# A change to a kernel

A Trainium2 kernel in Tile. Each change is traced through the code before it is run; then its result is given, and at the end why.

## The inputs

From the reference program:

~~~python
D_MODEL = 2048
BATCH = 1
SEQ = 256
DEPTH = 2
N_A = DEPTH // 2
N_B = DEPTH - N_A
MIX_W = D_MODEL
MEM_HEADS = 4
MEM_HEAD_DIM = 128
MEM_W = MEM_HEADS * MEM_HEAD_DIM
CHUNK = 128
G_HEADS = 12
G_DIM = 128
G_W = G_HEADS * G_DIM
MLA_HEADS = 12
NOPE_DIM = 128
ROPE_DIM = 64
V_DIM = 128
Q_RANK = 512
KV_RANK = 512
Q_BLOCK = 128
ROPE_THETA = 10000.0
D_FF = 5632
CONV_W = 3
EPS = 1e-6
kernel_name = "yoco_gmlp_mla_memxattn_convffn"
_drawn_inputs = setup_inputs
def setup_inputs(seed: int = 0) -> dict:
    key = jax.random.key(seed)
    ks = jax.random.split(key, 26)
    def nrm(k, shape, scale):
        return jax.random.normal(k, shape, jnp.float32) * scale
    def gain(k, shape):
        return 1.0 + 0.05 * jax.random.normal(k, shape, jnp.float32)
    D = D_MODEL
    return {
        "x": nrm(ks[0], (BATCH, SEQ, D), 1.0),
        "mem": nrm(ks[1], (BATCH, 256, D), 1.0),
        "positions": (jnp.arange(SEQ, dtype=jnp.int32)[None, :]
                      + jax.random.randint(ks[2], (BATCH, 1), 0, 1024, dtype=jnp.int32)),
        "g_mix": gain(ks[3], (DEPTH, D)),
        "g_ffn": gain(ks[4], (DEPTH, D)),
        "g_final": gain(ks[5], (D,)),
        "w_in_a": nrm(ks[6], (N_A, D, 2 * G_W + MEM_W), D ** -0.5),
        "g_v": gain(ks[7], (N_A, G_W)),
        "w_sp": nrm(ks[8], (N_A, G_HEADS, CHUNK, CHUNK), CHUNK ** -0.5),
        "b_sp": 1.0 + 0.1 * jax.random.normal(ks[9], (N_A, G_HEADS, CHUNK), jnp.float32),
        "g_kv": gain(ks[10], (D,)),
        "w_kv_a": nrm(ks[11], (D, KV_RANK + ROPE_DIM), D ** -0.5),
        "g_kv_lat": gain(ks[12], (KV_RANK,)),
        "w_in_b": nrm(ks[13], (N_B, D, Q_RANK + MEM_W), D ** -0.5),
        "g_q_lat": gain(ks[14], (N_B, Q_RANK)),
        "w_uq": nrm(ks[15], (N_B, Q_RANK, MLA_HEADS * (NOPE_DIM + ROPE_DIM)), Q_RANK ** -0.5),
        "w_uk": nrm(ks[16], (N_B, KV_RANK, MLA_HEADS, NOPE_DIM), KV_RANK ** -0.5),
        "w_uv": nrm(ks[17], (N_B, KV_RANK, MLA_HEADS, V_DIM), KV_RANK ** -0.5),
        "g_mem": gain(ks[18], (DEPTH, D)),
        "w_mem_kv": nrm(ks[19], (DEPTH, D, 2 * MEM_W), D ** -0.5),
        "w_out": nrm(ks[20], (DEPTH, MIX_W, D), MIX_W ** -0.5),
        "w_ffn_up": nrm(ks[21], (DEPTH, D, 2 * D_FF), D ** -0.5),
        "conv_w": nrm(ks[22], (DEPTH, CONV_W, 2 * D_FF), CONV_W ** -0.5),
        "conv_b": nrm(ks[23], (DEPTH, 2 * D_FF), 0.01),
        "w_ffn_down": nrm(ks[24], (DEPTH, D_FF, D), D_FF ** -0.5),
    }
def setup_inputs(seed=0):
    import zlib
    import numpy as np
    out = dict(_drawn_inputs(seed))
    spreads = {}
    factors = {'g_v': 3.061,
     'g_kv': 5.241,
     'g_kv_lat': 5.228,
     'g_q_lat': 8.0,
     'g_mem': 8.0,
     'conv_b': 6.249}
    for name, (base, spread) in spreads.items():
        noise = np.random.default_rng([zlib.crc32(name.encode()), seed]).standard_normal(out[name].shape)
        drawn = base * np.exp(spread * noise) if base else spread * noise
        out[name] = __import__('jax').numpy.asarray(drawn.astype(out[name].dtype))
    for name, factor in factors.items():
        out[name] = (out[name] * factor).astype(out[name].dtype)
    return out
~~~

## The kernel

This version passes the check below. Parts that the changes do not touch are left out, as marked.

~~~python
import math
from contextlib import ExitStack, nullcontext
import concourse.bass as bass
import concourse.tile as tile
from concourse import mybir
from concourse.masks import make_identity
F32 = mybir.dt.float32
F32R = mybir.dt.float32r
I32 = mybir.dt.int32
BF16 = mybir.dt.bfloat16
AF = mybir.ActivationFunctionType
ALU = mybir.AluOpType
AX = mybir.AxisListType
P = 128
D = 2048
S = 256
NB = D // P
GH = 12
GW = GH * 128
MH = 4
MW = 512
FF = 5632
FB = FF // P
QR = 512
KR = 512
ROPE = 64
HALF = ROPE // 2
THETA = 10000.0
EPS = 1e-6
FF_GROUPS = (4, 4, 3)
PLACE = 19
WARM = 10
def exact_pieces(value, bits, count):
    pieces, rest = [], value
    for _ in range(count):
        e = math.floor(math.log2(rest)) if rest > 0 else 0
        q = 2.0 ** (e - bits + 1)
        p = math.floor(rest / q) * q
        pieces.append(p)
        rest -= p
        if rest <= 0:
            break
    return pieces
def two_pi_pieces(scale, bits, count):
    from fractions import Fraction
    digits = Fraction(
# ... lines 47 to 61 left out
class Pending(list):
    def some(self):
        for f in self.pop(0) if self else ():
            f()
    def ask(self, steps, counts):
        for n in counts:
            self.append(steps[:n])
            steps = steps[n:]
        assert not steps
class Turn:
    def __init__(self, nc, p, small, n):
        self.nc, self.p, self.n = nc, p, n
        self.small = small.rearrange("p (b n c) -> p b n c", b=4, c=32)
    def squares(self, first, count):
        src = self.p[:, first * P : (first + count) * P].rearrange("p (n b c) -> p n b c", n=count, b=4)
        self.nc.vector.transpose(self.small[:, :, first : first + count, :].rearrange("p b n c -> p n b c"), src)
    def place(self, q, b):
        lanes = lambda i: slice(32 * i, 32 * i + 32)
        out = self.p[lanes(b)].rearrange("p (n q c) -> p n q c", n=self.n, q=4)[:, :, q, :]
        self.nc.sync.dma_start(out=out, in_=self.small[lanes(q), b])
    def places(self):
        return [lambda q=q, b=b: self.place(q, b) for q in range(4) for b in range(4)]
class Kernel:
    def __init__(self, ctx, tc, t, out):
        self.tc, self.nc, self.t, self.out = tc, tc.nc, t, out
        self.ctx = ctx
        self.n = 0
        self.pending = Pending()
        pool = lambda name, bufs=1, **k: ctx.enter_context(tc.tile_pool(name=name, bufs=bufs, **k))
        self.cp = pool("cp")
        self.wp = pool("wp")
        self.ap = pool("ap")
        self.ps = pool("ps", 8, space=bass.MemoryType.PSUM)
    def uid(self, s):
        self.n += 1
        return f"{s}_{self.n}"
    def psum(self, dt=F32):
        return self.ps.tile([P, 512], dt, tag="ps", name=self.uid("ps"))
    def tmp(self, pool, shape, tag, bufs=2, dt=F32):
        return pool.tile(shape, dt, tag=tag, name=self.uid(tag), bufs=bufs)
    def chunk(self, src, nk, ncol, gains=None, twice=False, place=PLACE):
        nc, n = self.nc, nk * ncol
        raw = self.wp.tile([P, 1024], F32, tag="raw", name=self.uid("raw"), bufs=4)
        hi = self.wp.tile([P, 1088], F32R, tag="whi", name=self.uid("whi"), bufs=4)
        lo = self.wp.tile([P, 1088], F32R, tag="wlo", name=self.uid("wlo"), bufs=4)
        hi, lo = (x[:, place : place + 1024] for x in (hi, lo))
# ... lines 108 to 126 left out
    def both_halves(self, src, gain):
        nc = self.nc
        raw = self.wp.tile([P, 1024], F32, tag="raw", name=self.uid("raw"), bufs=4)
        hi = self.wp.tile([P, 1088], F32R, tag="whi", name=self.uid("whi"), bufs=4)
        lo = self.wp.tile([P, 1088], F32R, tag="wlo", name=self.uid("wlo"), bufs=4)
        raw = raw.rearrange("p (o c) -> p o c", o=2)
        hi, lo = (x[:, : 2 * (512 + PLACE)].rearrange("p (o c) -> p o c", o=2)[:, :, :512] for x in (hi, lo))
        src = src.rearrange("p k (o c) -> p (k o) c", o=2)
        def load(o, engine=nc.sync):
            engine.dma_start(out=raw[:, o], in_=src[:, o])
        def parts(o):
            nc.scalar.activation(hi[:, o], raw[:, o], AF.Copy, scale=gain)
            nc.vector.scalar_tensor_tensor(lo[:, o], raw[:, o], gain, hi[:, o].bitcast(F32), ALU.mult, ALU.subtract)
        return load, parts, hi, lo
    def rows(self, w, c0, ncol):
        v = w.rearrange("(k p) c -> p k c", p=P)
        return lambda k, nk: v[:, k : k + nk, c0 : c0 + ncol]
    def mm_fm(self, jobs):
        mm = self.nc.tensor.matmul
        for acc, wh, wl, x, first, last in jobs:
            mm(acc, wh, x[:, :S], start=first, stop=False)
            mm(acc, wh, x[:, S:], start=False, stop=False)
        for acc, wh, wl, x, first, last in jobs:
            mm(acc, wl, x[:, :S], start=False, stop=last)
    def gemm_fm(self, src, kbs, nblk, rhs, evict, nk=2, gain=None, hooks={}):
        banks = [self.psum() for _ in range(nblk // 2)]
        accs = [bank[:, i * S : (i + 1) * S] for bank in banks for i in range(2)]
        chunks = list(range(0, len(kbs), nk))
        for c0 in range(0, len(chunks), 2):
            jobs = []
            for c in chunks[c0 : c0 + 2]:
                g = None if gain is None else [gain(kbs[c + i]) for i in range(nk)]
                hi, lo = self.chunk(src(kbs[c], nk), nk, nblk * P, g)
                for b in range(nblk):
                    cols = slice(b * P, (b + 1) * P)
                    for i in range(nk):
                        kk = c + i
                        first = kk == 0 and b % 2 == 0
                        jobs.append((accs[b], hi[:, i, cols], lo[:, i, cols], rhs(kbs[kk]), first, kk == len(kbs) - 1 and b % 2 == 1))
            self.mm_fm(jobs)
            for c in range(c0, min(c0 + 2, len(chunks))):
                for f in hooks.get(c, ()):
                    f()
        for b, bank in enumerate(banks):
            evict(2 * b, bank.rearrange("p (b s) -> p b s", b=2))
    def mm_tm(self, acc, x, tb, wh, wl, first, last):
        mm = self.nc.tensor.matmul
        xh, xl = x[:, tb * P : (tb + 1) * P], x[:, S + tb * P : S + (tb + 1) * P]
        mm(acc, xh, wh, start=first, stop=False)
        mm(acc, xh, wl, start=False, stop=False)
        mm(acc, xl, wh, start=False, stop=last)
    def gemm_tm(self, src, nkb, ncol, lhs, evict, nk=2, gain=None, hooks={}, late=0):
# ... lines 179 to 181 left out
        ET = mybir.EngineType
        def half(c, tb, hi, lo):
            for i in range(nk):
                k = c * nk + i
                self.mm_tm(accs[tb][:, :ncol], lhs(k), tb, hi[:, i, :], lo[:, i, :], k == 0, k == nkb - 1)
        def columns(c, hi, lo, h):
            s = slice(h * S, (h + 1) * S)
            for i in range(nk):
                k = c * nk + i
                self.mm_tm(accs[1 + h][:, :S], lhs(k), 1, hi[:, i, s], lo[:, i, s], k == 0, k == nkb - 1)
        kept = []
        with order(ET.PE):
# ... lines 194 to 206 left out
            with order(ET.DVE, ET.Activation):
# ... lines 208 to 213 left out
                else:
                    for tb in range(2):
                        evict(tb, accs[tb])
    def scaled(self, out, acc, r):
        self.nc.vector.tensor_tensor(out, acc, r.rearrange("p (o s) -> p o s", o=1).to_broadcast([P, 2, S]), ALU.mult)
    def split(self, hl, x):
        nc = self.nc
        nc.scalar.activation(hl[:, :S], x, AF.Copy)
        nc.vector.tensor_tensor(hl[:, S:], x, hl[:, :S].bitcast(F32), ALU.subtract)
    def split_pair(self, hl, x):
        nc = self.nc
        nc.scalar.activation(hl[:, :, :S], x, AF.Copy)
        nc.vector.tensor_tensor(hl[:, :, S:], x, hl[:, :, :S].bitcast(F32), ALU.subtract)
    def split_gain(self, hl, x, g):
        nc = self.nc
        nc.scalar.activation(hl[:, :S], x, AF.Copy, scale=g)
        nc.vector.scalar_tensor_tensor(hl[:, S:], x, g, hl[:, :S].bitcast(F32), ALU.mult, ALU.subtract)
    def rstd(self, out, sums, n, pool, tag):
        nc = self.nc
        shape = list(out.shape)
        v = self.tmp(pool, shape, tag + "v", 1)
        r = self.tmp(pool, shape, tag + "r", 1)
        q = self.tmp(pool, shape, tag + "q", 1)
        nc.vector.tensor_scalar(v, sums, 1.0 / n, EPS, ALU.mult, ALU.add)
        nc.scalar.activation(r, v, AF.Sqrt)
        nc.vector.reciprocal(r, r)
        nc.vector.tensor_tensor(q, r, r, ALU.mult)
        nc.vector.scalar_tensor_tensor(q, q, -0.5, v, ALU.mult, ALU.mult)
        nc.vector.scalar_tensor_tensor(out, q, 1.5, r, ALU.add, ALU.mult)
    def rstd_bc(self, out, ssum, n):
        acc = self.psum()
        self.nc.tensor.matmul(acc[:, :S], self.ones, ssum, start=True, stop=True)
        self.rstd(out, acc[:, :S], n, self.cp, "rb")
    def square_add(self, ssum, x, first, pool):
        nc = self.nc
        q = self.tmp(pool, [P, 2, S], "sq", 2)
        nc.gpsimd.tensor_tensor(q, x, x, ALU.mult)
        if first:
            nc.gpsimd.tensor_tensor(ssum, q[:, 0, :], q[:, 1, :], ALU.add)
        else:
            for i in range(2):
                nc.gpsimd.tensor_tensor(ssum, ssum, q[:, i, :], ALU.add)
    def constants(self):
        nc, cp = self.nc, self.cp
        self.ones = cp.tile([P, P], F32, name="ones")
        nc.vector.memset(self.ones, 1.0)
        self.gT = cp.tile([P, NG], F32, name="gT")
# ... lines 261 to 264 left out
        self.cT = cp.tile([P, 2, 4, FB * 2], F32, name="cT")
        warm = self.psum()
        for i in range(WARM):
            nc.tensor.matmul(warm[:, :P], self.ones, self.ones, start=True, stop=True)
    def masks(self):
        nc, cp = self.nc, self.cp
        self.ident = cp.tile([P, P], F32, name="ident")
        make_identity(nc, self.ident)
        self.keep = cp.tile([P, P], F32, name="keep")
# ... lines 274 to 278 left out
        self.fold = cp.tile([P, P], F32, name="fold")
        for h in range(2):
            nc.vector.tensor_tensor(self.fold[:, h * ROPE : (h + 1) * ROPE], i2[:, 0, :], i2[:, 1, :], ALU.add)
        self.mask = cp.tile([P, 3 * P], F32, name="mask")
# ... lines 283 to 288 left out
    def columns(self):
        self.nc.sync.dma_start(out=self.gT, in_=self.t["gains"])
    def gain(self, name, k):
        c = self.g[name] + k
        return self.gT[:, c : c + 1]
    def rope_angles(self, rt):
        nc, t = self.nc, self.t
        pi = rt.tile([P, 2], I32, name="pos_i")
        nc.sync.dma_start(out=pi, in_=t["positions"])
        pos = rt.tile([P, 2], F32, name="pos")
        nc.vector.tensor_copy(pos, pi)
        inv = rt.tile([P, HALF], F32, name="inv")
        for i, v in enumerate(INV_FREQ):
            nc.gpsimd.memset(inv[:, i : i + 1], v)
        ang = rt.tile([P, 2, HALF], F32, name="ang")
        for a in range(2):
            nc.vector.tensor_scalar(ang[:, a, :], inv, pos[:, a : a + 1], None, ALU.mult)
        k = rt.tile([P, 2, HALF], F32, name="turns")
        magic = 12582912.0
        for scale, pieces in ((4096.0, two_pi_pieces(4096, 7, 9)), (1.0, two_pi_pieces(1, 10, 5))):
            nc.vector.tensor_scalar(k, ang, 1.0 / (2 * math.pi * scale), magic, ALU.mult, ALU.add)
            nc.vector.tensor_scalar(k, k, magic, None, ALU.subtract)
            for p in pieces:
                nc.vector.scalar_tensor_tensor(ang, k, -p, ang, ALU.mult, ALU.add)
        nc.vector.tensor_scalar(ang, ang, 3.1415925, -3.1415925, ALU.min, ALU.max)
        cos = rt.tile([P, 2, P], F32, name="cos")
        sin = rt.tile([P, 2, P], F32, name="sin")
        sn = rt.tile([P, 2, HALF], F32, name="sn")
        nc.scalar.activation(sn, ang, AF.Sin)
        nc.scalar.activation(k, ang, AF.Sin, scale=0.5)
        nc.vector.tensor_tensor(k, k, k, ALU.mult)
        for tb in range(2):
# ... lines 321 to 327 left out
    def rope_tables(self):
        nc, cp = self.nc, self.cp
        self.cosT = cp.tile([P, S], F32, name="cosT")
        self.sinT = cp.tile([P, S], F32, name="sinT")
        acc = self.psum()
        for i, x in enumerate(self.rope):
            for a in range(2):
                nc.tensor.transpose(acc[:, i * S + a * P : i * S + (a + 1) * P], x[:, a, :], self.ident)
        nc.vector.tensor_copy(self.cosT, acc[:, :S])
        nc.vector.tensor_copy(self.sinT, acc[:, S:])
    def squares(self, total, x, h, pool):
        nc = self.nc
        x = x[:, 4 * h : 4 * h + 4, :]
        if h == 0:
            nc.scalar.activation(total, x, AF.Square)
            return
        sq = self.tmp(pool, [P, 4, S], "sq4", 2)
        nc.scalar.activation(sq, x, AF.Square)
        nc.vector.tensor_tensor(total, total, sq, ALU.add)
    def both_sums(self, total, pool):
        nc = self.nc
        ssum = self.tmp(pool, [P, S], "ssum0", 2)
        nc.vector.tensor_tensor(total[:, 0:2], total[:, 0:2], total[:, 2:4], ALU.add)
        nc.vector.tensor_tensor(ssum, total[:, 0, :], total[:, 1, :], ALU.add)
        acc = self.psum()
        for tb in range(2):
            nc.tensor.matmul(acc[:, S + tb : S + tb + 1], ssum[:, tb * P : (tb + 1) * P], self.ones[:, 0:1], start=True, stop=True)
        return acc
    def column_rstd(self, acc, rt, pool):
        self.rstd(rt, acc[:, S : S + 2], D, self.cp, "rt")
        diag = self.tmp(pool, [P, 2, P], "diag", 2)
        for tb in range(2):
            self.nc.vector.tensor_scalar(diag[:, tb, :], self.ident, rt[:, tb : tb + 1], None, ALU.mult)
        return diag
    def row_rstd(self, acc, rb, diag):
        self.nc.tensor.matmul(acc[:, :S], self.ones, diag.rearrange("p a c -> p (a c)"), start=True, stop=True)
        self.nc.vector.tensor_copy(rb, acc[:, :S])
    def start(self):
        nc, t, tc = self.nc, self.t, self.tc
        self.x = self.ap.tile([P, NB, S], F32, name="xT")
        self.xhl = self.ap.tile([P, NB, 512], F32R, tag="xhl", name=self.uid("xhl"))
        mhl = self.ap.tile([P, NB, 512], F32R, tag="big", name=self.uid("memhl"))
        self.kT = [pool.tile([P, MH, S], F32, name=self.uid("kT")) for pool in (self.mk, self.cp)]
        self.mv = [pool.tile([P, 2, MW], F32, name=self.uid("mv")) for pool in (self.mk, self.cp)]
        self.rt = self.cp.tile([P, 2], F32, name="rt0")
        self.rb = self.tmp(self.cp, [P, S], "rbc", 2)
        with tc.tile_pool(name="st", bufs=1) as st:
            self.gp = st
            mT = st.tile([P, NB, S], F32, name="memT")
            mrt = st.tile([P, 2], F32, name="mrt")
            mrb = st.tile([P, S], F32, name="mrb")
            mparts = st.tile([P, 4, S], F32, name="mparts")
            xparts = st.tile([P, 4, S], F32, name="xparts")
            def mem(k, n):
                nc.sync.dma_start(out=mT[:, k : k + n, :], in_=t["mem"][:, k : k + n, :])
            def load(h):
                k = slice(4 * h, 4 * h + 4)
                nc.sync.dma_start(out=self.x[:, k, :], in_=t["x"][:, k, :])
            def operand(h):
                for k in range(2 * h, 2 * h + 2):
                    self.split_gain(self.xhl[:, k, :], self.x[:, k, :], self.gain("g_mix", k))
            call = lambda f, *a: lambda: f(*a)
            sums = lambda x, parts, *hs: [call(self.squares, parts, x, h, st) for h in hs]
            kept = {}
            def ask(name, parts):
                kept[name] = self.both_sums(parts, st)
            def columns(name, rt):
                kept[name + "d"] = self.column_rstd(kept[name], rt, st)
            def rows(name, rb):
                self.row_rstd(kept[name], rb, kept[name + "d"])
            def ek(l, b, acc):
                self.scaled(self.kT[l][:, b : b + 2, :], acc, mrb)
            def ev(l, tb, acc):
                nc.scalar.activation(self.mv[l][:, tb, :], acc, AF.Copy, scale=mrt[:, tb : tb + 1])
            m = lambda k: mhl[:, k, :]
            w = t["w_mem_kv"]
            pair = lambda bank: bank.rearrange("p (b s) -> p b s", b=2)
            banks = [self.psum() for _ in range(4)]
            accs = [bank[:, i * S : (i + 1) * S] for bank in banks[:2] for i in range(2)]
            hooks = {
                3: sums(mT, mparts, 0), 7: sums(mT, mparts, 1), 8: [call(load, 0)], 10: [call(load, 1)],
                11: sums(mT, mparts, 2), 12: [call(load, 2)], 14: [call(load, 3)], 15: sums(mT, mparts, 3) + [call(ask, "m", mparts)],
            }
            pieces = {1: (1, 1), 2: (2, 2), 4: (4, 4), 8: (8, 4), 12: (12, 4)}
            mm = nc.tensor.matmul
            for k in range(NB):
                wload, parts, hi, lo = self.both_halves(self.rows(w[0], 0, 2 * MW)(k, 1), self.gain("g_mem", k))
                if k == 0:
                    wload(1, nc.scalar)
                    mem(0, 1)
                    self.columns()
                    wload(0)
                    self.split(mhl[:, 0, :], mT[:, 0, :])
                    parts(1)
                    parts(0)
                else:
                    if k in pieces:
# ... lines 425 to 430 left out
                    elif k % 2 == 0:
                        self.split_pair(mhl[:, k : k + 2, :], mT[:, k : k + 2, :])
                    for o in order:
                        parts(o)
                cols = lambda x, b: x[:, 1, b * P : (b + 1) * P]
                self.mm_fm([(accs[b], cols(hi, b), cols(lo, b), m(k), k == 0 and b % 2 == 0, k == NB - 1 and b % 2 == 1) for b in range(4)])
                for tb in range(2):
                    xh, xl = m(k)[:, tb * P : (tb + 1) * P], m(k)[:, S + tb * P : S + (tb + 1) * P]
                    mm(banks[2 + tb], xh, hi[:, 0], start=k == 0, stop=False)
                    mm(banks[2 + tb], xl, hi[:, 0], start=False, stop=False)
                for tb in range(2):
                    mm(banks[2 + tb], m(k)[:, tb * P : (tb + 1) * P], lo[:, 0], start=False, stop=k == NB - 1)
                for f in hooks.get(k, ()):
                    f()
            late = []
            hooks = (
                {
                    0: [self.masks, call(columns, "m", mrt)],
                    1: [call(rows, "m", mrb)],
                    2: [lambda: [ev(0, tb, banks[2 + tb]) for tb in range(2)], lambda: [ek(0, 2 * b, pair(banks[b])) for b in range(2)]],
                    **{3 + i: [call(operand, i)] for i in range(5)},
                },
                {
                    0: [lambda: [f() for f in late], call(operand, 5)], 1: [call(operand, 6)] + sums(self.x, xparts, 0), 2: [call(operand, 7)] + sums(self.x, xparts, 1),
                    3: sums(self.x, xparts, 2), 4: sums(self.x, xparts, 3), 5: [call(ask, "x", xparts)],
                    6: [lambda: nc.sync.dma_start(out=self.cT, in_=t["conv"]), call(columns, "x", self.rt)],
                    7: [call(rows, "x", self.rb)],
                },
            )
            g = lambda k: self.gain("g_mem", NB + k)
            self.gemm_fm(self.rows(w[1], MW, MW), list(range(NB)), MH, m, lambda b, acc: late.append(call(ek, 1, b, acc)), gain=g, hooks=hooks[0])
            self.gemm_tm(self.rows(w[1], 0, MW), NB, MW, m, lambda tb, acc: ev(1, tb, acc), gain=g, hooks=hooks[1])
    def memory_scores(self, l, h, q, pool, p):
        nc = self.nc
        acc = self.psum()
        for sb in range(2):
            nc.tensor.matmul(
                acc[:, sb * S : (sb + 1) * S], q[:, sb * P : (sb + 1) * P], self.kT[l][:, h, :], start=True, stop=True
            )
        scale = 128 ** -0.5
        mx = self.tmp(pool, [P, 2], "mx", 4)
        nc.vector.tensor_reduce(mx, acc.rearrange("p (a m) -> p a m", a=2), AX.X, ALU.max)
        nc.vector.tensor_scalar(mx, mx, -scale, None, ALU.mult)
        a4 = acc.rearrange("p (a m c) -> p a m c", a=2, m=2)
        den = self.tmp(pool, [P, 2], "den", 4)
        for sb in range(2):
            nc.scalar.activation(p[:, sb], a4[:, sb], AF.Exp, bias=mx[:, sb : sb + 1], scale=scale, accum_out=den[:, sb : sb + 1])
        nc.vector.reciprocal(den, den)
        for sb in range(2):
            nc.scalar.activation(p[:, sb], p[:, sb], AF.Copy, scale=den[:, sb : sb + 1])
    def memory_out(self, l, h, pT, hl):
        nc, v = self.nc, self.mv[l]
        o = self.psum()
        for mb in range(2):
            nc.tensor.matmul(o[:, :S], v[:, mb, h * P : (h + 1) * P], pT[:, mb * S : (mb + 1) * S], start=mb == 0, stop=mb == 1)
        self.split(hl[:, GH + h, :], o[:, :S])
    def add_residual(self, j, acc):
        x = self.x[:, j : j + 2, :]
        self.nc.vector.tensor_tensor(x, acc, x, ALU.add)
    def new_hl(self):
        self.xhl = self.ap.tile([P, NB, 512], F32R, tag="xhl", name=self.uid("xhl"))
        self.ssum = self.tmp(self.cp, [P, S], "ssum", 2)
    def next_operand(self, j, gain):
        x = self.x[:, j : j + 2, :]
        if gain is None:
            self.split_pair(self.xhl[:, j : j + 2, :], x)
        else:
            for i in range(2):
                self.split_gain(self.xhl[:, j + i, :], x[:, i, :], gain(j + i))
        self.square_add(self.ssum, x, j == 0, self.cp)
    def w_out(self, l, hl, order, hooks={}):
        self.new_hl()
        def group(g):
            def evict(b, acc):
                self.add_residual(4 * g + b, acc)
                self.next_operand(4 * g + b, lambda j: self.gain("g_ffn", l * NB + j))
            self.gemm_fm(self.rows(self.t["w_out"][l], g * 512, 512), order, 4, lambda k: hl[:, k, :], evict, hooks=hooks if g == 0 else {})
        for g in range(4):
            group(g)
    def ffn(self, l, after=None, to_tokens=None, tokens=None):
        nc, t = self.nc, self.t
        rb = self.tmp(self.cp, [P, S], "rbc", 2)
        xhl, ssum = self.xhl, self.ssum
        first = {3: [lambda: self.rstd_bc(rb, ssum, D)]}
        up, down = t["w_ffn_up"][l], t["w_ffn_down"][l]
        with self.tc.tile_pool(name=self.uid("ff"), bufs=1) as fp:
            g0 = 0
            for part, ng in enumerate(FF_GROUPS):
                h = self.ap.tile([P, NB, 512], F32R, tag="big", name=self.uid("h"))
                def conv(b, acc):
                    a = self.tmp(fp, [P, 2, S], "a", 2)
                    self.scaled(a, acc, rb)
                    c = self.tmp(fp, [P, 2, S], "c", 3)
                    for i in range(2):
                        w = lambda j: self.cT[:, l, j, b + i : b + i + 1]
                        nc.scalar.activation(c[:, i, :], a[:, i, :], AF.Identity, scale=w(2), bias=w(3))
                        for j in (1, 0):
                            o = c[:, i, 2 - j :]
                            nc.vector.scalar_tensor_tensor(o, a[:, i, : S - 2 + j], w(j), o, ALU.mult, ALU.add)
                    return c
                for g in range(g0, g0 + ng):
                    gate = self.tmp(fp, [P, 4, S], "gate", 2)
                    def eg(b, acc):
                        c = conv(4 * g + b, acc)
                        nc.scalar.activation(gate[:, b : b + 2, :], c, AF.Silu)
                    def ev(b, acc):
                        c = conv(FB + 4 * g + b, acc)
                        hv = self.tmp(fp, [P, 2, S], "hv", 2)
                        nc.vector.tensor_tensor(hv, gate[:, b : b + 2, :], c, ALU.mult)
                        j = 4 * (g - g0) + b
                        self.split_pair(h[:, j : j + 2, :], hv)
                    ks = list(range(NB))
                    extra = [to_tokens.get((g, i), {}) if to_tokens is not None else {} for i in range(2)]
# ... lines 544 to 556 left out
                    def ed(b, acc):
                        self.add_residual(4 * j + b, acc)
                        if last:
                            after(4 * j + b)
                    self.gemm_fm(src, list(range(4 * ng)), 4, lambda k: h[:, k, :], ed)
                g0 += ng
    def layer_a(self):
        nc, t, tc = self.nc, self.t, self.tc
        w, xhl, rt, rb = t["w_in_a"][0], self.xhl, self.rt, self.rb
        x = lambda k: xhl[:, k, :]
        ks = list(range(NB))
        with ExitStack() as ctx:
            la = ctx.enter_context(tc.tile_pool(name="la", bufs=1))
            vn = la.tile([P, 2, GW], F32, name="vn")
            vs = la.tile([P, 2, 3], F32, name="vs")
            zhooks = ({2: [lambda: self.rope_angles(la)]}, {4: [self.rope_tables]}, {})
            for c in range(3):
                def evz(tb, acc):
                    cols = slice(c * 512, (c + 1) * 512)
                    nc.scalar.activation(vn[:, tb, cols], acc, AF.Gelu, scale=rt[:, tb : tb + 1])
                    nc.scalar.activation(acc, vn[:, tb, cols], AF.Square, accum_out=vs[:, tb, c : c + 1])
                self.gemm_tm(self.rows(w, GW + c * 512, 512), NB, 512, x, evz, hooks=zhooks[c])
            vt = la.tile([P, 2], F32, name="vt")
            vr = la.tile([P, 2], F32, name="vr")
            nc.vector.tensor_reduce(vt, vs, AX.X, ALU.add)
            self.rstd(vr, vt, GW, self.cp, "rt")
            for tb in range(2):
                nc.vector.tensor_scalar(vn[:, tb, :], vn[:, tb, :], vr[:, tb : tb + 1], None, ALU.mult)
            qm = la.tile([P, MH, S], F32, name="qm")
            wT = la.tile([P, GH, P], F32, name="wT")
            bb = la.tile([P, GH, P], F32, name="bb")
            def spatial_weights():
                nc.sync.dma_start(out=bb, in_=t["b_sp"][0].rearrange("(o g) t -> o g t", o=1).to_broadcast([P, GH, P]))
                nc.sync.dma_start(out=wT, in_=t["w_sp"])
                for g in range(0, GH, 4):
                    mask = self.keep.rearrange("p (o t) -> p o t", o=1).to_broadcast([P, 4, P])
                    nc.vector.tensor_tensor(wT[:, g : g + 4, :], wT[:, g : g + 4, :], mask, ALU.mult)
            def gates(g0):
                for g in range(g0, g0 + 3):
                    acc = self.psum()
                    cols = slice(g * P, (g + 1) * P)
                    for n in range(2):
                        nc.tensor.matmul(acc[:, n * P : (n + 1) * P], vn[:, n, cols], wT[:, g, :], start=True, stop=True)
                    for n in range(2):
                        nc.vector.scalar_tensor_tensor(
                            vn[:, n, cols], acc[:, n * P : (n + 1) * P], self.gain("g_v", g), bb[:, g, :], ALU.mult, ALU.add
                        )
            def eq(b, acc):
                self.scaled(qm[:, b : b + 2, :], acc, rb)
            hooks = {1: [spatial_weights], **{4 + i: [lambda i=i: gates(3 * i)] for i in range(4)}}
            self.gemm_fm(self.rows(w, 2 * GW, MW), ks, MH, x, eq, hooks=hooks)
            hl = self.ap.tile([P, NB, 512], F32R, tag="big", name=self.uid("mainhl"))
            pm, small = (la.tile([P, MH * 512], F32, name=name) for name in ("pm", "small"))
            turned = Turn(nc, pm, small, 4 * MH)
            def scores(h):
                view = pm[:, 512 * h : 512 * (h + 1)].rearrange("p (m a c) -> p a m c", m=2, a=2)
                self.memory_scores(0, h, qm[:, h, :], la, view)
            def out(h):
                self.memory_out(0, h, pm[:, 512 * h : 512 * (h + 1)], hl)
            each = lambda f, *hs: [lambda h=h: f(h) for h in hs]
            mhooks = {2: each(scores, 0, 1), 4: each(scores, 2, 3) + [lambda: turned.squares(0, 8)]}, {0: [lambda: turned.squares(8, 8)]}, {5: each(out, *range(MH))}
            for c in range(3):
                def eu(b, acc):
                    g = 4 * c + b
                    u = self.tmp(la, [P, 2, S], "u", 2)
                    self.scaled(u, acc, rb)
                    nc.scalar.activation(u, u, AF.Gelu)
                    u4 = u.rearrange("p g (n t) -> p g n t", n=2)
                    v4 = vn[:, :, g * P : (g + 2) * P].rearrange("p n (g t) -> p g n t", g=2)
                    nc.vector.tensor_tensor(u4, u4, v4, ALU.mult)
                    self.split_pair(hl[:, g : g + 2, :], u)
                if c == 1:
                    self.pending.ask(turned.places(), [0] * 6 + [2] * 8)
                with tc.manual_schedule(engines={mybir.EngineType.SP}) if c else nullcontext():
                    self.gemm_fm(self.rows(w, c * 512, 512), ks, 4, x, eu, hooks=mhooks[c])
            self.w_out(0, hl, [12, 13, 14, 15] + list(range(12)))
    def layer_b(self):
        nc, t, tc = self.nc, self.t, self.tc
        xhl, ssum = self.xhl, self.ssum
        rb = self.tmp(self.cp, [P, S], "rbc", 2)
        w, wkv = t["w_in_b"][0], t["w_kv_a"]
        gm = lambda k: self.gain("g_mix", NB + k)
        gk = lambda k: self.gain("g_kv", k)
        ks = list(range(NB))
        x = lambda k: xhl[:, k, :]
        mm, tt = nc.tensor.matmul, nc.vector.tensor_tensor
        with tc.tile_pool(name="lb", bufs=1) as lb:
            ctx = ExitStack()
            qhl = lb.tile([P, 4, 512], F32R, name="qhl")
            chl = lb.tile([P, 4, 512], F32R, name="chl")
            krs = lb.tile([P, 2, S], F32R, name="krs")
            qm = lb.tile([P, MH, S], F32, name="qm1")
            lt = ctx.enter_context(tc.tile_pool(name="lt", bufs=1))
            def latent(name):
                lat = lt.tile([P, 4, S], F32, name=name)
                sums = lt.tile([P, S], F32, name=name + "s")
                def evict(b, acc):
                    self.scaled(lat[:, b : b + 2, :], acc, rb)
                    self.square_add(sums, lat[:, b : b + 2, :], b == 0, self.cp)
                def finish(dst, n, gain):
                    r = self.tmp(lt, [P, S], "lr", 2)
                    self.rstd_bc(r, sums, n)
                    for b in range(4):
                        tt(lat[:, b, :], lat[:, b, :], r, ALU.mult)
                        self.split_gain(dst[:, b, :], lat[:, b, :], self.gain(gain, b))
                return evict, finish
            def rotate(a):
                other = self.tmp(lb, [P, S], "rs", 2)
                nc.vector.stream_shuffle(other, a, [i ^ 16 for i in range(32)])
                r = self.tmp(lb, [P, S], "rm", 2)
                tt(r, a, self.cosT, ALU.mult)
                tt(other, other, self.sinT, ALU.mult)
                tt(r, r, other, ALU.add)
                return r
            ek, fk = latent("ck")
            self.gemm_fm(self.rows(wkv, 0, KR), ks, 4, x, ek, gain=gk, hooks={3: [lambda: self.rstd_bc(rb, ssum, D)]})
            eq, fq = latent("ql")
            self.gemm_fm(self.rows(w, 0, QR), ks, 4, x, eq, gain=gm, hooks={4: [lambda: fk(chl, KR, "g_kv_lat")]})
            kr = lt.tile([P, S], F32, name="kr")
            acc = self.psum()[:, :S]
            for c in range(0, NB, 8):
                both = self.chunk(self.rows(wkv, KR, ROPE)(c, 8), 8, ROPE, [gk(c + i) for i in range(8)], twice=True)
                for i in range(8):
                    for o in range(2):
                        mm(acc, both[:, i, :], x(c + i)[:, o * S : (o + 1) * S], start=c + i + o == 0, stop=c + i + o == NB)
            def rotary_key():
                nc.scalar.activation(kr, acc, AF.Copy)
                sums = self.psum()
                mm(sums[:, :S], self.fold, kr, start=True, stop=True)
                tt(kr, sums[:, :S], rb, ALU.mult)
                r = rotate(kr)
                nc.scalar.activation(krs[:, 0, :], r, AF.Copy)
                tt(krs[:, 1, :], r, krs[:, 0, :].bitcast(F32), ALU.subtract)
            def em(b, acc):
                self.scaled(qm[:, b : b + 2, :], acc, rb)
            hooks = {2: [rotary_key], 5: [lambda: fq(qhl, QR, "g_q_lat")]}
            self.gemm_fm(self.rows(w, QR, MW), ks, MH, x, em, gain=gm, hooks=hooks)
            hl = self.ap.tile([P, NB, 512], F32R, tag="big", name=self.uid("mainhl"))
            scratch = self.ap.tile([P, NB * 512], F32, tag="xhl", name="scratch")
            v = scratch[:, : 2 * GW].rearrange("p (a c) -> p a c", a=2)
            wuv = t["w_uv"][0].rearrange("r h v -> r (h v)")
            def values(c):
                def ev(tb, acc):
                    nc.scalar.activation(v[:, tb, c * 512 : (c + 1) * 512], acc, AF.Copy)
                self.gemm_tm(self.rows(wuv, c * 512, 512), 4, 512, lambda k: chl[:, k, :], ev)
            values(0)
            ctx.close()
            lp = ctx.enter_context(tc.tile_pool(name="lp", bufs=1))
            wuq = t["w_uq"][0]
            wuk = t["w_uk"][0].rearrange("r h n -> r (h n)")
            HD = 128 + ROPE
            scale = HD ** -0.5
            qn, qr, kn, pa = {}, {}, {}, {}
            def queries(pr):
# ... lines 711 to 713 left out
                for c in range(0, 4, 2):
                    hi, lo = self.chunk(src(c, 2), 2, 2 * HD)
                    jobs = []
                    for j, a in enumerate(accs):
                        cols = slice(j * P, (j + 1) * P)
                        jobs += [(a, hi[:, i, cols], lo[:, i, cols], qhl[:, c + i, :], c + i == 0 and j != 1, c + i == 3 and j != 0) for i in range(2)]
                    self.mm_fm(jobs)
                qn[pr] = self.tmp(lp, [P, 2, S], "qn", 2)
                nc.scalar.activation(qn[pr], banks[0].rearrange("p (j s) -> p j s", j=2), AF.Copy)
                r = rotate(accs[2])
                qr[pr] = self.tmp(lp, [P, 2, S], "qr", 2, F32R)
                for j in range(2):
                    own, far = (slice(o * ROPE, (o + 1) * ROPE) for o in (j, 1 - j))
                    nc.scalar.activation(qr[pr][own, j, :], r[own, :], AF.Copy)
                    tt(qr[pr][far, j, :], r[own, :], qr[pr][own, j, :].bitcast(F32), ALU.subtract)
            def keys(pr):
                kn[pr] = self.tmp(lp, [P, 2, S], "kn", 2)
                def ev(b, acc):
                    nc.scalar.activation(kn[pr][:, b : b + 2, :], acc, AF.Copy)
                self.gemm_fm(self.rows(wuk, pr * 256, 256), list(range(4)), 2, lambda k: chl[:, k, :], ev, nk=4)
            def scores(h):
                pr, j = divmod(h, 2)
                sc = self.psum()
                part = (slice(0, P), slice(P, 3 * P))
                for qb in range(2):
                    n = P * (qb + 1)
                    o = sc[:, part[qb]]
                    q = slice(qb * P, (qb + 1) * P)
                    mm(o, qn[pr][:, j, q], kn[pr][:, j, :n], start=True, stop=False)
                    for i in range(2):
                        mm(o, qr[pr][:, j, q], krs[:, i, :n], start=False, stop=i == 1)
                mx = self.tmp(lp, [P, 2], "mx", 4)
                den = self.tmp(lp, [P, 2], "den", 4)
                p = self.tmp(lp, [P, 3 * P], "p", 3)
                for qb in range(2):
                    nc.vector.tensor_tensor_reduce(
                        p[:, part[qb]], sc[:, part[qb]], self.mask[:, part[qb]], 1.0, -3e38, ALU.add, ALU.max, mx[:, qb : qb + 1]
                    )
                nc.vector.tensor_scalar(mx, mx, -scale, None, ALU.mult)
                for qb in range(2):
                    nc.scalar.activation(
                        p[:, part[qb]], p[:, part[qb]], AF.Exp, bias=mx[:, qb : qb + 1], scale=scale, accum_out=den[:, qb : qb + 1]
                    )
                nc.vector.reciprocal(den, den)
                for qb in range(2):
                    nc.vector.tensor_scalar(p[:, part[qb]], p[:, part[qb]], den[:, qb : qb + 1], None, ALU.mult)
                pa[h] = p
            def turn(h):
                p = pa.pop(h)
                acc = self.psum()
                for i in range(3):
                    nc.tensor.transpose(acc[:, i * P : (i + 1) * P], p[:, i * P : (i + 1) * P], self.ident)
                pT = self.tmp(lp, [P, 512], "pT", 3)
                nc.scalar.activation(pT[:, : 3 * P], acc[:, : 3 * P], AF.Copy)
                pa[h] = pT
            def attend(h):
                pT = pa.pop(h)
                o = self.psum()
                cols = slice(h * P, (h + 1) * P)
                mm(o[:, :S], v[:, 0, cols], pT[:, :S], start=True, stop=False)
                mm(o[:, P:S], v[:, 1, cols], pT[:, S : S + P], start=False, stop=True)
                self.split(hl[:, h, :], o[:, :S])
            pm = scratch[:, 2 * GW : 2 * GW + MH * 512]
            memory = Turn(nc, pm, lp.tile([P, MH * 512], F32, name="small"), 4 * MH)
            def mscores(h):
                self.memory_scores(1, h, qm[:, h, :], lp, pm[:, 512 * h : 512 * (h + 1)].rearrange("p (m a c) -> p a m c", m=2, a=2))
            def mout(h):
                self.memory_out(1, h, pm[:, 512 * h : 512 * (h + 1)], hl)
# ... lines 782 to 804 left out
    def run(self):
        nc, tc, t = self.nc, self.tc, self.t
        self.constants()
        with tc.tile_pool(name="mk", bufs=1) as self.mk:
            ET = mybir.EngineType
# ... lines 810 to 814 left out
        with tc.tile_pool(name="fin", bufs=1) as fin:
            xt = fin.tile([P, 2, D], F32, name="xt")
            sums = fin.tile([P, 2, 5], F32, name="fsums")
            r = fin.tile([P, 2], F32, name="froot")
            half = fin.tile([P, 1], F32, name="fexp")
# ... lines 820 to 823 left out
            def gains():
                gb.append(slot()[:, :D])
                nc.sync.dma_start(out=gb[0], in_=t["g_final"].rearrange("(o d) -> o d", o=1).to_broadcast([P, D]))
            def turn(j, a):
                src = self.x[:, j : j + 8, a * P : (a + 1) * P].rearrange("p j (b c) -> p j b c", b=4)
                dst = small[:, :, a, j : j + 8, :].rearrange("p b j c -> p j b c")
                tc.keep_in_program_order(nc.vector.transpose(dst, src))
            def place(q, b):
                lanes = lambda i: slice(32 * i, 32 * i + 32)
                out = xt[lanes(b)].rearrange("p a d -> p (a d)").rearrange("p (j q c) -> p j q c", j=2 * NB, q=4)[:, :, q, :]
                tc.keep_in_program_order(nc.sync.dma_start(out=out, in_=small[lanes(q), b].rearrange("p a j c -> p (a j) c")))
            one = lambda x, tb: x[:, tb : tb + 1]
            def add(tb, c, acc, n, last, scaled=True):
                o = xt[:, tb, c]
                nc.vector.tensor_tensor(o, acc, o, ALU.add)
                if not last:
                    return
                junk = self.tmp(fin, [P, 512], "fjunk", 2)[:, : c.stop - c.start]
                nc.vector.tensor_tensor_reduce(
                    junk, o, o, 1.0 / D, EPS if n == 0 else sums[:, tb, n - 1 : n], ALU.mult, ALU.add, sums[:, tb, n : n + 1]
                )
                if scaled:
                    nc.vector.tensor_tensor(o, o, gb[0][:, c], ALU.mult)
            def root(tb, n):
                nc.gpsimd.tensor_tensor(one(r, tb), sums[:, tb, n : n + 1], half, ALU.pow)
            def both(tb, c):
                y = xt[:, tb, c]
                nc.vector.scalar_tensor_tensor(y, y, one(r, tb), gb[0][:, c], ALU.mult, ALU.mult)
            def scale(tb, c):
                y = xt[:, tb, c]
                nc.vector.tensor_scalar(y, y, one(r, tb), None, ALU.mult)
            def scale_act(tb, c):
                y = xt[:, tb, c]
                nc.scalar.activation(y, y, AF.Copy, scale=one(r, tb))
            def store(engine, tb, c):
                engine.dma_start(out=self.out[0, tb * P : (tb + 1) * P, c], in_=xt[:, tb, c])
# ... lines 860 to 891 left out
INV_FREQ = [float(1.0 / (THETA ** (2.0 * i / ROPE))) for i in range(HALF)]
GAINS = (("g_mem", 32), ("g_mix", 32), ("g_ffn", 32), ("g_kv", 16), ("g_v", 12), ("g_kv_lat", 4), ("g_q_lat", 4))
NG = sum(n for _, n in GAINS)
_INS = ["g_final", "w_in_a", "b_sp", "w_kv_a", "w_in_b", "w_uq", "w_uk", "w_uv", "w_mem_kv", "w_out", "w_ffn_up", "w_ffn_down"]
# ... lines 896 to 911 left out
    parts = [pairs[:, :, :, :128].reshape(QR, GH // 2, 256), pairs[:, :, :, 128:][:, :, :, rope].reshape(QR, GH // 2, 2 * ROPE)]
    out["w_uq"] = np.concatenate(parts, axis=2).reshape(1, QR, -1)
    return {name: np.ascontiguousarray(v) for name, v in out.items()}
def kernel(**inputs):
# ... lines 916 to 919 left out
    for name, a in laid_out(inputs).items():
        arrays[f"in_{name}"] = a
        t[name] = nc.dram_tensor(f"in_{name}", a.shape, mybir.dt.from_np(a.dtype), kind="ExternalInput").ap()
    out = nc.dram_tensor("out_y", (1, S, D), F32, kind="ExternalOutput").ap()
# ... lines 924 to 928 left out
~~~

## The check

Each version is built for the chip and then run in the instruction-level simulator with its race detector on. The run must end, and the outputs must be finite and agree with the reference within bounds. A version can fail by a data race, a semaphore race, a deadlock, NaN or inf, wrong values, a read of memory that it has not written, or a refusal by the build. The simulator fills memory that was never written with NaN and refuses most reads of bytes that still belong to an earlier tile. Tile gives a tile its slot at its first write; tiles of one tag take their slots in the order in which the code first writes them, while other ready work may be reordered; a deadlock over slots is found when the kernel is built.

## Change 1, to the kernel above

~~~diff
--- before.py
+++ after.py
@@ -367,8 +367,8 @@
         self.x = self.ap.tile([P, NB, S], F32, name="xT")
         self.xhl = self.ap.tile([P, NB, 512], F32R, tag="xhl", name=self.uid("xhl"))
         mhl = self.ap.tile([P, NB, 512], F32R, tag="big", name=self.uid("memhl"))
-        self.kT = [pool.tile([P, MH, S], F32, name=self.uid("kT")) for pool in (self.mk, self.cp)]
-        self.mv = [pool.tile([P, 2, MW], F32, name=self.uid("mv")) for pool in (self.mk, self.cp)]
+        self.kT = [self.mk.tile([P, MH, 2 * S], F32R, name="kT0"), self.cp.tile([P, MH, S], F32, name="kT1")]
+        self.mv = [self.mk.tile([P, 2, 2, MW], F32R, name="mv0"), self.cp.tile([P, 2, MW], F32, name="mv1")]
         self.rt = self.cp.tile([P, 2], F32, name="rt0")
         self.rb = self.tmp(self.cp, [P, S], "rbc", 2)
         with tc.tile_pool(name="st", bufs=1) as st:
@@ -396,9 +396,20 @@
             def rows(name, rb):
                 self.row_rstd(kept[name], rb, kept[name + "d"])
             def ek(l, b, acc):
-                self.scaled(self.kT[l][:, b : b + 2, :], acc, mrb)
+                if l == 1:
+                    self.scaled(self.kT[1][:, b : b + 2, :], acc, mrb)
+                    return
+                k = self.tmp(st, [P, 2, S], "k0", 1)
+                self.scaled(k, acc, mrb)
+                self.split_pair(self.kT[0][:, b : b + 2, :], k)
             def ev(l, tb, acc):
-                nc.scalar.activation(self.mv[l][:, tb, :], acc, AF.Copy, scale=mrt[:, tb : tb + 1])
+                r = mrt[:, tb : tb + 1]
+                if l == 1:
+                    nc.scalar.activation(self.mv[1][:, tb, :], acc, AF.Copy, scale=r)
+                    return
+                hi, lo = self.mv[0][:, tb, 0, :], self.mv[0][:, tb, 1, :]
+                nc.scalar.activation(hi, acc, AF.Copy, scale=r)
+                nc.vector.scalar_tensor_tensor(lo, acc, r, hi.bitcast(F32), ALU.mult, ALU.subtract)
             m = lambda k: mhl[:, k, :]
             w = t["w_mem_kv"]
             pair = lambda bank: bank.rearrange("p (b s) -> p b s", b=2)
@@ -463,10 +474,16 @@
     def memory_scores(self, l, h, q, pool, p):
         nc = self.nc
         acc = self.psum()
+        mm, k = nc.tensor.matmul, self.kT[l][:, h, :]
         for sb in range(2):
-            nc.tensor.matmul(
-                acc[:, sb * S : (sb + 1) * S], q[:, sb * P : (sb + 1) * P], self.kT[l][:, h, :], start=True, stop=True
-            )
+            o, cols = acc[:, sb * S : (sb + 1) * S], slice(sb * P, (sb + 1) * P)
+            if l == 1:
+                mm(o, q[:, cols], k, start=True, stop=True)
+                continue
+            qh, ql = q[:, cols], q[:, S + sb * P : S + (sb + 1) * P]
+            mm(o, qh, k[:, :S], start=True, stop=False)
+            mm(o, qh, k[:, S:], start=False, stop=False)
+            mm(o, ql, k[:, :S], start=False, stop=True)
         scale = 128 ** -0.5
         mx = self.tmp(pool, [P, 2], "mx", 4)
         nc.vector.tensor_reduce(mx, acc.rearrange("p (a m) -> p a m", a=2), AX.X, ALU.max)
@@ -480,9 +497,17 @@
             nc.scalar.activation(p[:, sb], p[:, sb], AF.Copy, scale=den[:, sb : sb + 1])
     def memory_out(self, l, h, pT, hl):
         nc, v = self.nc, self.mv[l]
+        mm, cols = nc.tensor.matmul, slice(h * P, (h + 1) * P)
         o = self.psum()
         for mb in range(2):
-            nc.tensor.matmul(o[:, :S], v[:, mb, h * P : (h + 1) * P], pT[:, mb * S : (mb + 1) * S], start=mb == 0, stop=mb == 1)
+            m = slice(mb * S, (mb + 1) * S)
+            if l == 1:
+                mm(o[:, :S], v[:, mb, cols], pT[:, m], start=mb == 0, stop=mb == 1)
+                continue
+            hi, lo = (x[:, m] for x in pT)
+            mm(o[:, :S], v[:, mb, 0, cols], hi, start=mb == 0, stop=False)
+            mm(o[:, :S], v[:, mb, 0, cols], lo, start=False, stop=False)
+            mm(o[:, :S], v[:, mb, 1, cols], hi, start=False, stop=mb == 1)
         self.split(hl[:, GH + h, :], o[:, :S])
     def add_residual(self, j, acc):
         x = self.x[:, j : j + 2, :]
@@ -582,7 +607,7 @@
             self.rstd(vr, vt, GW, self.cp, "rt")
             for tb in range(2):
                 nc.vector.tensor_scalar(vn[:, tb, :], vn[:, tb, :], vr[:, tb : tb + 1], None, ALU.mult)
-            qm = la.tile([P, MH, S], F32, name="qm")
+            qm = la.tile([P, MH, 2 * S], F32R, name="qm")
             wT = la.tile([P, GH, P], F32, name="wT")
             bb = la.tile([P, GH, P], F32, name="bb")
             def spatial_weights():
@@ -602,7 +627,9 @@
                             vn[:, n, cols], acc[:, n * P : (n + 1) * P], self.gain("g_v", g), bb[:, g, :], ALU.mult, ALU.add
                         )
             def eq(b, acc):
-                self.scaled(qm[:, b : b + 2, :], acc, rb)
+                q = self.tmp(la, [P, 2, S], "u", 2)
+                self.scaled(q, acc, rb)
+                self.split_pair(qm[:, b : b + 2, :], q)
             hooks = {1: [spatial_weights], **{4 + i: [lambda i=i: gates(3 * i)] for i in range(4)}}
             self.gemm_fm(self.rows(w, 2 * GW, MW), ks, MH, x, eq, hooks=hooks)
             hl = self.ap.tile([P, NB, 512], F32R, tag="big", name=self.uid("mainhl"))
@@ -611,10 +638,16 @@
             def scores(h):
                 view = pm[:, 512 * h : 512 * (h + 1)].rearrange("p (m a c) -> p a m c", m=2, a=2)
                 self.memory_scores(0, h, qm[:, h, :], la, view)
+            ph, pl = (la.tile([P, MH * 512], F32R, name=name) for name in ("ph", "pl"))
+            def parts(h):
+                cols = slice(512 * h, 512 * (h + 2))
+                nc.scalar.activation(ph[:, cols], pm[:, cols], AF.Copy)
+                nc.vector.tensor_tensor(pl[:, cols], pm[:, cols], ph[:, cols].bitcast(F32), ALU.subtract)
             def out(h):
-                self.memory_out(0, h, pm[:, 512 * h : 512 * (h + 1)], hl)
+                cols = slice(512 * h, 512 * (h + 1))
+                self.memory_out(0, h, (ph[:, cols], pl[:, cols]), hl)
             each = lambda f, *hs: [lambda h=h: f(h) for h in hs]
-            mhooks = {2: each(scores, 0, 1), 4: each(scores, 2, 3) + [lambda: turned.squares(0, 8)]}, {0: [lambda: turned.squares(8, 8)]}, {5: each(out, *range(MH))}
+            mhooks = {2: each(scores, 0, 1), 4: each(scores, 2, 3) + [lambda: turned.squares(0, 8)]}, {0: [lambda: turned.squares(8, 8)]}, {2: each(parts, 0, 2), 5: each(out, *range(MH))}
             for c in range(3):
                 def eu(b, acc):
                     g = 4 * c + b
~~~

### Trace

1. The diff, hunk by hunk.
 - `start`: `kT0` in `self.mk` becomes [P, 4, 512] F32R and `mv0` becomes [P, 2, 2, 512] F32R. The layer-1 tiles keep their shapes, in `cp`.
 - `ek`, `ev`: layer 0 writes hi and lo parts; a new tag `k0` in `st`, one buffer of [P, 2, 256] F32.
 - `memory_scores`: layer 0 issues three matmuls per `sb` into one half of a PSUM bank.
 - `memory_out`: layer 0 issues three matmuls per `mb`, with `pT` a pair of tiles.
 - `layer_a`: `qm` becomes [P, 4, 512] F32R; `eq` goes through a temporary of tag `u` and `split_pair`.
 - `layer_a`: new tiles `ph`, `pl`, each [P, 2048] F32R in `la`; a new `parts(h)`, called at hook 2 of the third `u` product; `out` reads `ph` and `pl`.

2. Who writes the layer-0 keys and values? `ek(0, 2 * b, pair(banks[b]))` for b = 0, 1 gives columns 0:2 and 2:4 of `kT0`. `split_pair(hl, x)` writes `hl[:, :, :S]` and `hl[:, :, S:]`, so all 4 x 512 columns are covered. `ev(0, tb, ...)` writes `mv0[:, tb, 0]` by ScalarE and `mv0[:, tb, 1]` by VectorE for tb = 0, 1, and that covers the tile. The second `k0` waits for the first's readers because the tag has one buffer; those readers are the two instructions of `split_pair`, issued just before. There is no cycle.

3. Do the score groups accumulate correctly? For sb = 0, `mm(o, qh, k[:, :S], start=True, ...)` clears the bank's bits and overwrites columns 0:256; the two others add. For sb = 1 the start clears the bits again, after the three products of sb = 0 have all been issued. TensorE matmuls complete in program order, and the Trainium skill's PSUM page says that `first_mm` clears bits and not data, so the finished half keeps its sums. Only a group still open would be harmed, and none is.

4. Shapes of those operands: `qm[:, h, :]` is [P, 512]; `q[:, S + sb * P : S + (sb + 1) * P]` is 256:384 and then 384:512, the lo halves. The keys `k[:, :S]` and `k[:, S:]` are 256 wide. Every operand is F32R, matching the pairs that `mm_fm` uses. The output is 256 fp32, half a bank, and is legal.

5. `memory_out`: at mb = 0 the first product starts the group, with v[:, 0, 0, cols] against `ph` columns 0:256. At mb = 1 the last product stops it. The terms are hi·hi, hi·lo and lo·hi for each mb, so only lo·lo is dropped. Values follow the scheme of the other split products.

6. Are `ph` and `pl` written before `out` reads them? `parts(0)` covers columns 0:1024 and `parts(2)` covers 1024:2048. They are issued at hook 2, and `out` at hook 5 of the same product. `parts` reads `pm`, which `Turn.place` fills. `self.pending.ask(turned.places(), [0] * 6 + [2] * 8)` counts 16 places, which agrees with 4 x 4. Where `some()` is called lies in lines left out; whether all places precede hook 2 of c = 2 cannot be read there. The ask is made at c = 1.

7. `eq` and tag `u`: [P, 2, S] F32 with two buffers, the same shape as in `eu`. The two `eq` tiles are written and read within `eq`, before any `eu` tile is first written. No tile is held across, so a slot always comes free.

8. Is there room in SBUF during `layer_a`? The growth is large, so the tiles are added up per partition, in bytes.
 - `ap`: `xT` 16 x 256 x 4 = 16384; `xhl` 16 x 512 x 4 = 32768; `big` 32768. Sum 81920.
 - `wp`: `raw` 4 x 4096 = 16384; `whi` 4 x 4352 = 17408; `wlo` 17408. Sum 51200.
 - `mk`, after: `kT0` 4 x 512 x 4 = 8192; `mv0` 2 x 2 x 512 x 4 = 8192. Sum 16384; before, 8192.
 - `cp`, the larger printed tiles only: `kT1` 4096, `mv1` 4096, `cT` 2816, `sq` 4096, `rbc` 2048, `ssum` 2048, `cosT` and `sinT` 2048, the three `rb` temporaries 3072, `mask` 1536, `ones`, `ident`, `keep` and `fold` 2048, `gT` 528. Sum 28432.
 - `la`, after: `vn` 2 x 1536 x 4 = 12288; `qm` 8192; `wT` 6144; `bb` 6144; `pm` 8192; `small` 8192; `ph` 8192; `pl` 8192; `u` 4096. Sum 69632, and the rope tiles add about 3000.
 Printed total after: 81920 + 51200 + 16384 + 28432 + 69632 = 247568, without the rope tiles.

9. What is the limit? The Trainium skill's SBUF page gives 224 KiB active per partition on trn2, 229376 bytes, and about 208 KiB when the descriptor scratch is reserved. The old kernel's total is 247568 less 28672 (`mk` 8192, `qm` 4096, `ph` and `pl` 16384), that is 218896, or 221900 or so with the rope tiles. That lies above 208 KiB (212992) yet under 224 KiB, so the passing code must run with a smaller scratch, set in lines left out. The physical size still bounds it: 247568 exceeds 229376 by 18192 bytes.

10. Could overlapping lifetimes close the gap? Without `offset=`, slots are shared only within a tag. `ph`, `pl`, `pm`, `small`, `vn`, `qm`, `wT` and `bb` bear different names in a one-buffer pool; `pm` and `small`, made by the same kind of generator, are both live in the passing code and must already be distinct. `mk` cannot be closed, because `memory_scores(0, ...)` and `memory_out(0, ...)` read `kT0` and `mv0` inside `layer_a`. `st` was left with its `with` block and is not in the sum. Even dropping the printed `cp` temporaries `sq`, `rb`, `rbc` and `ssum` (11264) leaves 236304, still over.

11. Weighing: operands, flags and first writes of the changed code hold on the printed lines; the places' timing in step 6 rests partly on lines left out. The space is the deciding fault. It depends on no schedule and is met before anything runs: the pools open in `layer_a` ask for about 242 KiB of 224 KiB. The forecast is that the build finds no space for `la` and refuses the kernel.

Verdict before the run: the build refuses it (chance of passing: 4 in 100).

### Result

The version was refused by the build.

~~~text
ValueError: Not enough space for pool "la" with 71.28125 kb per partition, max_allocated=0 in MemoryType.SB. There was 45.9375 kb per partition left
  Pool allocated at kernel.py:594
  line 957, in kernel: with tile.TileContext(nc, schedule_with_timeline_sim=True) as tc, ExitStack() as ctx:
~~~

## Trying a fix

Step 8 finds it: `la` asks 71.28125 kb where 45.9375 kb remain after the doubled `mk`, 25.34375 kb short. `ph` and `pl` must reuse dead `small` and `qm` (16 kb), and `pm` and `small` dead `wT` and `bb` (12 kb). Step 6's places likely end only at hook 5.

~~~diff
--- before.py
+++ after.py
@@ -608,7 +608,7 @@
             for tb in range(2):
                 nc.vector.tensor_scalar(vn[:, tb, :], vn[:, tb, :], vr[:, tb : tb + 1], None, ALU.mult)
-            qm = la.tile([P, MH, 2 * S], F32R, name="qm")
-            wT = la.tile([P, GH, P], F32, name="wT")
-            bb = la.tile([P, GH, P], F32, name="bb")
+            qm = la.tile([P, MH, 2 * S], F32R, tag="qm", name="qm")
+            wT = la.tile([P, GH, P], F32, tag="wT", name="wT")
+            bb = la.tile([P, GH, P], F32, tag="bb", name="bb")
             def spatial_weights():
                 nc.sync.dma_start(out=bb, in_=t["b_sp"][0].rearrange("(o g) t -> o g t", o=1).to_broadcast([P, GH, P]))
@@ -634,10 +634,10 @@
             self.gemm_fm(self.rows(w, 2 * GW, MW), ks, MH, x, eq, hooks=hooks)
             hl = self.ap.tile([P, NB, 512], F32R, tag="big", name=self.uid("mainhl"))
-            pm, small = (la.tile([P, MH * 512], F32, name=name) for name in ("pm", "small"))
+            pm, small = (la.tile([P, MH * 512], F32, tag=tag, name=name) for name, tag in (("pm", "wT"), ("small", "bb")))
             turned = Turn(nc, pm, small, 4 * MH)
             def scores(h):
                 view = pm[:, 512 * h : 512 * (h + 1)].rearrange("p (m a c) -> p a m c", m=2, a=2)
                 self.memory_scores(0, h, qm[:, h, :], la, view)
-            ph, pl = (la.tile([P, MH * 512], F32R, name=name) for name in ("ph", "pl"))
+            ph, pl = (la.tile([P, MH * 512], F32R, tag=tag, name=name) for name, tag in (("ph", "bb"), ("pl", "qm")))
             def parts(h):
                 cols = slice(512 * h, 512 * (h + 2))
@@ -648,5 +648,5 @@
                 self.memory_out(0, h, (ph[:, cols], pl[:, cols]), hl)
             each = lambda f, *hs: [lambda h=h: f(h) for h in hs]
-            mhooks = {2: each(scores, 0, 1), 4: each(scores, 2, 3) + [lambda: turned.squares(0, 8)]}, {0: [lambda: turned.squares(8, 8)]}, {2: each(parts, 0, 2), 5: each(out, *range(MH))}
+            mhooks = {2: each(scores, 0, 1), 4: each(scores, 2, 3) + [lambda: turned.squares(0, 8)]}, {0: [lambda: turned.squares(8, 8)]}, {5: each(parts, 0, 2) + each(out, *range(MH))}
             for c in range(3):
                 def eu(b, acc):
~~~

The request falls by 28 kb to 43.28125 kb, under 45.9375. Each chain, `wT` to `pm`, `bb` to `small` to `ph`, `qm` to `pl`, is first written after the last use of its predecessor in code order, so no slot cycle arises. If one pending entry is taken per chunk, hook 2 would see only 12 of 16 places and would also block `ph`; hook 5 follows all 16. The left-out lines keep some risk. Chance of passing: 84 in 100.

The patched version passed the check.

The run confirms that `la` fits and the values agree; the patched version was not run on a chip. The patch cures the fault and keeps the split. "must reuse" is too strong: other ways to free 25952 bytes are not excluded. "Step 6's places likely end only at hook 5" guessed at left-out lines; no run tested the patch with `parts` left at hook 2, so whether the move was needed is open. Under the try's condition of one entry per chunk, `parts` at hook 2 would come before four of the places in code order: the first write of `ph` would wait for `small`, which those places still read, while they would wait for the same instruction's read of `pm`, a slot cycle. Given up is any overlap between tiles now sharing a slot.

## Why change 1 failed

A pool's whole size must fit in what the open pools leave, whatever the lifetimes of its tiles. The message compares the two sizes, and its 72992 bytes for `la` include the rope tiles, whose last use comes before `pm` is first written. Before the change the same rule held with 2720 bytes to spare: `la` took 52512 of 55232. A shared tag lowers the size, and the order is safe where the later tile is first written after the earlier one's last use has been issued, as `gates`, `scores` and the places are here.

On a chip. The build refuses this version, so no program exists and nothing reaches a chip.

The trace in hindsight. The forecast was right. Step 8 decided it, with steps 9 and 10. Its 69632 for `la` recounts; the remaining 3360 up to the message's 72992 is 2960 of rope tiles and 400 of small and padded ones. Step 9 inferred from the earlier kernel that more than 208 KiB is usable, which rested on left-out lines; the message bears it out, since the non-`la` tiles that step 8 lists, 177936, plus 47040 left make 224976. Step 6 left open whether all places precede `parts` at hook 2. The call to `some()` is not printed and neither run settles it: the refusal came before any schedule, and the patched version has `parts` at hook 5.

To carry over. When a change splits operands into hi and lo tiles, add up every pool open at once in bytes, including an outer pool that takes space from the inner one. Where the spare bytes do not cover the growth, one way is to give new tiles, by a shared tag, the slots of tiles whose last use comes earlier in the code.
